# A change to a kernel

A Trainium2 kernel in Tile. Each change is traced through the code before it is run; then its result is given, and at the end why.

## The inputs

From the reference program:

~~~python
D_MODEL = 1024
BATCH = 1
SEQ = 2048
DEPTH = 1
HEAD_DIM = 64
D_MIX = D_MODEL
RG_WIDTH = 3 * D_MIX // 8
HG_WIDTH = 3 * D_MIX // 8
SC_WIDTH = D_MIX - RG_WIDTH - HG_WIDTH
RG_HEADS = RG_WIDTH // HEAD_DIM
HG_HEADS = HG_WIDTH // HEAD_DIM
RG_CONV = 4
SC_CONV = 3
FFN_CONV = 3
RG_C = 8.0
HG_CHUNK = 64
D_FF = 2816
PLE_DIM = 256
EPS = 1e-6
PROJ_SIZES = [RG_WIDTH, RG_WIDTH,
              HG_WIDTH, HG_WIDTH, HG_WIDTH, HG_WIDTH,
              SC_WIDTH, SC_WIDTH, SC_WIDTH]
N_PROJ = sum(PROJ_SIZES)
PROJ_SPLITS = [int(s) for s in np.cumsum(PROJ_SIZES)[:-1]]
kernel_name = 'hymba_style_rglru_hgrn2_shortconv_hybrid'
_drawn_inputs = setup_inputs
def setup_inputs(seed: int = 0) -> dict:
    key = jax.random.key(seed)
    ks = jax.random.split(key, 24)
    n = jax.random.normal
    f32 = jnp.float32
    u = jax.random.uniform(ks[10], (DEPTH, RG_WIDTH), f32, 0.9, 0.999)
    a0 = u ** (1.0 / RG_C)
    rg_lambda = jnp.log(a0) - jnp.log1p(-a0)
    return {
        'x': n(ks[0], (BATCH, SEQ, D_MODEL), f32),
        'p': n(ks[1], (DEPTH, BATCH, SEQ, PLE_DIM), f32),
        'norm_mix_gain': 1.0 + 0.02 * n(ks[2], (DEPTH, D_MODEL), f32),
        'w_in': n(ks[3], (DEPTH, D_MODEL, N_PROJ), f32) * D_MODEL ** -0.5,
        'rg_conv_w': n(ks[4], (DEPTH, RG_CONV, RG_WIDTH), f32) * RG_CONV ** -0.5,
        'rg_conv_b': 0.01 * n(ks[5], (DEPTH, RG_WIDTH), f32),
        'rg_w_r': n(ks[6], (DEPTH, RG_HEADS, HEAD_DIM, HEAD_DIM), f32) * HEAD_DIM ** -0.5,
        'rg_b_r': 0.01 * n(ks[7], (DEPTH, RG_HEADS, HEAD_DIM), f32),
        'rg_w_i': n(ks[8], (DEPTH, RG_HEADS, HEAD_DIM, HEAD_DIM), f32) * HEAD_DIM ** -0.5,
        'rg_b_i': 0.01 * n(ks[9], (DEPTH, RG_HEADS, HEAD_DIM), f32),
        'rg_lambda': rg_lambda,
        'hg_lower_bounds': 0.1 * n(ks[11], (DEPTH, HG_WIDTH), f32),
        'sc_conv_w': n(ks[12], (DEPTH, SC_CONV, SC_WIDTH), f32) * SC_CONV ** -0.5,
        'mix_out_gain': 1.0 + 0.02 * n(ks[13], (DEPTH, D_MIX), f32),
        'w_out': n(ks[14], (DEPTH, D_MIX, D_MODEL), f32) * D_MIX ** -0.5,
        'norm_ffn_gain': 1.0 + 0.02 * n(ks[15], (DEPTH, D_MODEL), f32),
        'ffn_w_up': n(ks[16], (DEPTH, D_MODEL, 2 * D_FF), f32) * D_MODEL ** -0.5,
        'ffn_conv_w': n(ks[17], (DEPTH, FFN_CONV, 2 * D_FF), f32) * FFN_CONV ** -0.5,
        'ffn_w_down': n(ks[18], (DEPTH, D_FF, D_MODEL), f32) * D_FF ** -0.5,
        'ple_w_proj': n(ks[19], (DEPTH, PLE_DIM, D_MODEL), f32) * PLE_DIM ** -0.5,
        'ple_w_gate': n(ks[20], (DEPTH, D_MODEL, D_MODEL), f32) * D_MODEL ** -0.5,
        'final_norm_gain': 1.0 + 0.02 * n(ks[21], (D_MODEL,), f32),
    }
def setup_inputs(seed=0):
    import zlib
    import numpy as np
    out = dict(_drawn_inputs(seed))
    spreads = {}
    factors = {'rg_b_r': 23.712,
     'rg_b_i': 8.0,
     'mix_out_gain': 4.031,
     'norm_ffn_gain': 5.063,
     'final_norm_gain': 7.536}
    for name, (base, spread) in spreads.items():
        noise = np.random.default_rng([zlib.crc32(name.encode()), seed]).standard_normal(out[name].shape)
        drawn = base * np.exp(spread * noise) if base else spread * noise
        out[name] = __import__('jax').numpy.asarray(drawn.astype(out[name].dtype))
    for name, factor in factors.items():
        out[name] = (out[name] * factor).astype(out[name].dtype)
    return out
~~~

## The kernel

This version passes the check below.

~~~python
from contextlib import ExitStack
import numpy as np
import concourse.bass as bass
import concourse.tile as tile
from concourse import mybir
from concourse._compat import with_exitstack
F32 = mybir.dt.float32
F32R = mybir.dt.float32r
I32 = mybir.dt.int32
AF = mybir.ActivationFunctionType
ALU = mybir.AluOpType
AX = mybir.AxisListType
P = 128
SEQ = 2048
NH = 2
TH = SEQ // NH
CH = 512
NC = TH // CH
D = 1024
KD = D // P
DFF = 2816
NJ = DFF // P
PLE = 256
NP = PLE // P
EPS = 1e-6
C = 64
NL = 6
JG = 4
VCOLS = [("g1", 8), ("g2", 8), ("g3", 8), ("gm", 8), ("rcw", 12), ("rcb", 3), ("rbr", 3), ("rbi", 3),
         ("lam", 3), ("hlb", 3), ("scw", 6), ("fcw", 132)]
VOFF = {}
NV = 0
for _n, _w in VCOLS:
    VOFF[_n] = NV
    NV += _w
KIDENT, KONES, KBLK = 0, 128, 256
NK = 384
@with_exitstack
def trunk(ctx, tc, xT, pT, w_in, w_out, w_up, w_down, w_pp, w_pg, wr_bd, wi_bd, vecs, consts, masks, out):
    nc = tc.nc
    cp = ctx.enter_context(tc.tile_pool(name="cp", bufs=1))
    wp = ctx.enter_context(tc.tile_pool(name="wp", bufs=3))
    bp = ctx.enter_context(tc.tile_pool(name="bp", bufs=34))
    sp = ctx.enter_context(tc.tile_pool(name="sp", bufs=4))
    mm = ctx.enter_context(tc.tile_pool(name="mm", bufs=2, space=bass.MemoryType.PSUM))
    sm = ctx.enter_context(tc.tile_pool(name="sm", bufs=4, space=bass.MemoryType.PSUM))
    ACT = nc.scalar.activation
    TT = nc.vector.tensor_tensor
    TS = nc.vector.tensor_scalar
    STT = nc.vector.scalar_tensor_tensor
    MUL, ADD, SUB = ALU.mult, ALU.add, ALU.subtract
    MM = nc.tensor.matmul
    uid = [0]
    last_act = [None]
    def nm(s):
        uid[0] += 1
        return f"{s}_{uid[0]}"
    def t4(name="t4", dt=F32):
        return bp.tile([P, TH], dt, tag="b", name=nm(name))
    def split_chunk(src, name, eng=None):
        t = t4(name, F32R)
        split(t[:, :CH], t[:, CH:], src, eng)
        return t
    def t2(name="t2"):
        return sp.tile([P, CH], F32, tag="t2", name=nm(name))
    def ps2(name="ps2"):
        return mm.tile([P, TH], F32, tag="mm", name=nm(name))
    def ps1(n=CH, name="ps1"):
        return sm.tile([P, n], F32, tag="sm", name=nm(name))
    def cks(c):
        return slice(c * CH, (c + 1) * CH)
    wlist = []
    def ffn_order():
        ev = []
        groups = [list(range(j0, min(j0 + JG, NJ))) for j0 in range(0, NJ, JG)]
        for gi, js in enumerate(groups):
            for i, j in enumerate(js):
                ev.append(("up", j, None))
                if gi > 0 and i == (0 if gi < len(groups) - 1 else len(js) - 1):
                    ev.append(("down", gi - 1, groups[gi - 1]))
        ev.append(("down", len(groups) - 1, groups[-1]))
        return ev
    def kc(w):
        return w.rearrange("p k c -> p (k c)")
    IN_UNITS = [9, 6, 12, 15, 10, 7, 13, 16, 11, 8, 14, 17, 0, 3, 1, 4, 2, 5, 20, 22, 18, 21, 23, 19]
    for _ in range(NH):
        wlist += [kc(w_in[m]) for m in IN_UNITS]
        wlist += [kc(w_out[m]) for _ in range(NC) for m in range(KD)]
        for ev, i, js in ffn_order():
            if ev == "up":
                wlist += [kc(w_up[i]), kc(w_up[NJ + i])]
            else:
                per = KD // len(js)
                for m0 in range(0, KD, per):
                    wlist.append(w_down[m0 : m0 + per, :, js[0] : js[-1] + 1, :].rearrange("m p j c -> p m (j c)"))
        wlist += [kc(w_pg[m]) for _ in range(NC) for m in range(KD)]
    wq = []
    wpos = [0]
    def w_issue():
        if wpos[0] >= len(wlist):
            return
        src = wlist[wpos[0]]
        wpos[0] += 1
        w = wp.tile([P, 2, D], F32R, tag="w", name=nm("w"))
        raw = wp.tile([P, D], F32, tag="wr", name=nm("wr"), bufs=2)
        dst = raw
        if len(src.shape) == 3:
            dst = dst.rearrange("p (a b) -> p a b", b=src.shape[2])
        nc.sync.dma_start(dst, src)
        split(w[:, 0, :], w[:, 1, :], raw)
        wq.append(w)
    def w_next(ahead=2):
        while len(wq) <= ahead and wpos[0] < len(wlist):
            w_issue()
        return wq.pop(0)
    def split(hi, lo, src, eng=None):
        last_act[0] = ACT(hi, src, AF.Copy)
        (eng or nc.vector).tensor_tensor(lo, src, hi.bitcast(F32), op=SUB)
    def wsl(w, k):
        return w[:, 0, k * P : (k + 1) * P], w[:, 1, k * P : (k + 1) * P]
    def mm3(ps, wk, rk, start, stop):
        MM(ps, wk[0], rk[0], start=start, stop=False)
        MM(ps, wk[0], rk[1], start=False, stop=False)
        MM(ps, wk[1], rk[0], start=False, stop=stop)
    def hsl(t):
        return t[:, :CH], t[:, CH:]
    def proj_gen(ps, w, hs, order=None, k0=0, k1=KD):
        order = order or list(range(KD))
        for i in range(k0, k1):
            k = order[i]
            mm3(ps, wsl(w, k), hsl(hs[k]), i == 0, i == len(order) - 1)
            yield
    def run(g):
        for _ in g:
            pass
    kt = cp.tile([P, NK], F32, name="kt")
    ident = kt[:, KIDENT : KIDENT + P]
    onecol = kt[:, KONES : KONES + 1]
    blk = kt[:, KBLK : KBLK + P]
    vt = cp.tile([P, NV], F32, name="vt")
    def vec(name, i):
        o = VOFF[name] + i
        return vt[:, o : o + 1]
    epsc = cp.tile([P, 1], F32, name="epsc")
    class Norm:
        def __init__(self):
            self.sqs = []
        def add(self, src, last=False, big=False):
            sq = t4("sq")[:, :CH] if big else t2("sq")
            ACT(sq, src, AF.Square)
            if self.sqs and not last:
                TT(self.sqs[0], self.sqs[0], sq, op=ADD)
            else:
                self.sqs.append(sq)
        def rstd(self):
            pm = ps1(4, "pm")
            n = len(self.sqs)
            for t in range(4):
                for i, sq in enumerate(self.sqs):
                    MM(pm[:, t : t + 1], sq[:, t * P : (t + 1) * P], onecol, start=i == 0, stop=i == n - 1)
            v = sp.tile([P, 16], F32, tag="tiny", name=nm("v"), bufs=4)
            m, r, s, u = (v[:, 4 * i : 4 * i + 4] for i in range(4))
            TS(m, pm, 1.0 / D, EPS, op0=MUL, op1=ADD)
            ACT(s, m, AF.Sqrt)
            nc.vector.reciprocal(r, s)
            TT(u, r, r, op=MUL)
            TT(u, u, m, op=MUL)
            TS(u, u, -0.5, 1.5, op0=MUL, op1=ADD)
            TT(r, r, u, op=MUL)
            self.r = r
        def bcast(self):
            pr = ps1(name="pr")
            for t in range(4):
                MM(pr[:, t * P : (t + 1) * P], self.r[:, t : t + 1].to_broadcast([P, P]), ident, start=True, stop=True)
            return pr
    def head_norm(y, gain, scale=1.0):
        sq = t4("sqh")
        ACT(sq, y, AF.Square, scale=scale)
        yield
        for c in range(NC):
            pm = ps1(name="pmh")
            MM(pm, blk, sq[:, cks(c)], start=True, stop=True)
            ACT(sq[:, cks(c)], pm, AF.Ln, bias=epsc)
        ACT(sq, sq, AF.Exp, scale=-0.5)
        STT(y, y, gain, sq, op0=MUL, op1=MUL)
    ms = cp.tile([P, 64], F32, name="ms")
    nc.vector.memset(ms, 0.0)
    lam = vt[:, VOFF["lam"] : VOFF["lam"] + 3]
    c_neg, c_y, c_s, c_s2, c_p, nc8, pc8 = (ms[:, 3 * i : 3 * i + 3] for i in range(7))
    lbw, lbs, hlb, hom = (ms[:, 24 + 3 * i : 27 + 3 * i] for i in range(4))
    g8 = ms[:, 40:43]
    def derived():
        TS(c_neg, lam, -1.0, None, op0=MUL)
        TT(c_y, lam, c_neg, op=ALU.min)
        ACT(c_y, c_y, AF.Exp)
        hl = vt[:, VOFF["hlb"] : VOFF["hlb"] + 3]
        TT(lbw, hl, hl, op=SUB)
        ACT(lbw, lbw, AF.Exp)
        nc.vector.reciprocal(lbs, lbw)
        TT(lbw, lbw, lbs, op=MUL)
        TT(hlb, lbw, lbw, op=SUB)
        TS(hom, hlb, -1.0, 1.0, op0=MUL, op1=ADD)
        TS(c_s, c_y, 2.0, None, op0=ADD)
        nc.vector.reciprocal(c_s2, c_s)
        TT(c_s, c_y, c_s2, op=MUL)
        TT(c_s2, c_s, c_s, op=MUL)
        nc.vector.memset(c_p, 1.0 / 17)
        for i in (15, 13, 11, 9, 7, 5, 3, 1):
            TT(c_p, c_p, c_s2, op=MUL)
            TS(c_p, c_p, 1.0 / i, None, op0=ADD)
        TT(c_p, c_p, c_s, op=MUL)
        TS(c_neg, c_neg, 0.0, None, op0=ALU.max)
        STT(c_p, c_p, 2.0, c_neg, op0=MUL, op1=ADD)
        TS(pc8, c_p, 8.0, None, op0=MUL)
        TS(nc8, c_p, -8.0, None, op0=MUL)
        TS(g8, vt[:, VOFF["gm"] + 3 : VOFF["gm"] + 6], 0.125, None, op0=MUL)
    rgw = cp.tile([P, 2, 3, P], F32, name="rgw")
    mk = cp.tile([P, NL, C], I32, name="mk")
    utail = cp.tile([P, 3, 3], F32, name="utail")
    ctail = cp.tile([P, 2, 2], F32, name="ctail")
    ftail = cp.tile([P, 2 * NJ, 2], F32, name="ftail")
    hcar = cp.tile([P, 3], F32, name="hcar")
    scar = cp.tile([P, 3, C], F32, name="scar")
    def conv(dst, src, taps, bias, tail, first, last):
        n = len(taps)
        if bias is None:
            ACT(dst, src, AF.Copy, scale=taps[0])
        else:
            ACT(dst, src, AF.Identity, scale=taps[0], bias=bias)
        for d in range(1, n):
            STT(dst[:, d:TH], src[:, 0 : TH - d], taps[d], dst[:, d:TH], op0=MUL, op1=ADD)
            if not first:
                STT(dst[:, 0:d], tail[:, n - 1 - d : n - 1], taps[d], dst[:, 0:d], op0=MUL, op1=ADD)
        if not last:
            nc.vector.tensor_copy(tail, src[:, TH - n + 1 : TH])
    def h_apply(dst, xs, gain, pr, pool=()):
        for k in range(KD):
            s = t2("hx")
            STT(s, xs[k], vec(gain, k), pr, op0=MUL, op1=MUL)
            dst[k] = split_chunk(s, "h", nc.gpsimd if k in pool else None)
            yield
    def stats_stream(hf, c):
        n = Norm()
        for k in range(KD):
            s = t2("xs")
            nc.gpsimd.dma_start(s, xT[k, :, hf * TH + c * CH : hf * TH + (c + 1) * CH])
            n.add(s)
        n.rstd()
        return n
    def stats_stream(hf, c):
        n = Norm()
        for k in range(KD):
            s = t2("xs")
            nc.gpsimd.dma_start(s, xT[k, :, hf * TH + c * CH : hf * TH + (c + 1) * CH])
            n.add(s)
        n.rstd()
        return n
    nc.vector.memset(epsc, EPS)
    warm = cp.tile([P, 1], F32, name="warm")
    ACT(warm, epsc, AF.Sqrt)
    h = [[None] * KD for _ in range(NC)]
    x0 = [[], []]
    def x0_load(c):
        for k in range(0, KD, 2):
            t = t4("x0")
            nc.sync.dma_start(t.rearrange("p (k t) -> p k t", k=2), xT[k : k + 2, :, cks(c)].rearrange("k p t -> p k t"))
            x0[c] += [t[:, :CH], t[:, CH:]]
    x0_load(0)
    nc.sync.dma_start(kt, consts)
    w_issue()
    nc.sync.dma_start(vt, vecs)
    x0_load(1)
    w_issue()
    norms = [Norm(), Norm()]
    for k in range(KD):
        norms[0].add(x0[0][k])
    norms[0].rstd()
    for i, _ in enumerate(h_apply(h[0], x0[0], "g1", norms[0].bcast(), (1, 3, 5, 7))):
        norms[1].add(x0[1][i])
    norms[1].rstd()
    for i, _ in enumerate(h_apply(h[1], x0[1], "g1", norms[1].bcast(), (1, 3, 5, 7))):
        pass
    with tc.issue_after(last_act[0].ins):
        derived()
    nc.scalar.dma_start(mk, masks)
    nc.scalar.dma_start(rgw[:, 0], wr_bd)
    nc.scalar.dma_start(rgw[:, 1], wi_bd)
    nc.vector.memset(hcar, 0.0)
    nc.vector.memset(scar, 0.0)
    for hf in range(NH):
        first, last = hf == 0, hf == NH - 1
        T0 = hf * TH
        mx = tc.alloc_tile_pool(name=f"mx{hf}", bufs=1)
        accs, qzs = [], []
        for i in range(NC):
            t = mx.tile([P, 8, P], F32, name=nm("acc"))
            nc.gpsimd.memset(t, 0.0)
            accs.append(t)
        for i in range(2):
            t = mx.tile([P, 8, 2, C], F32, name=nm("qz"))
            nc.gpsimd.memset(t, 0.0)
            qzs.append(t)
        y = [None] * KD
        z = {}
        def hg_f(j, ps):
            f, K = t4("f"), t4("K")
            ACT(f, ps, AF.Sigmoid)
            TS(f, f, hom[:, j : j + 1], hlb[:, j : j + 1], op0=MUL, op1=ADD)
            TS(K, f, -1.0, 1.0, op0=MUL, op1=ADD)
            T = t4("T")
            tl = [f]
            o = 0
            for l in range(NL):
                n = TH >> (l + 1)
                src = tl[-1].rearrange("p (n two) -> p n two", two=2)
                dst = T[:, o : o + n]
                TT(dst, src[:, :, 0], src[:, :, 1], op=MUL)
                tl.append(dst)
                o += n
            z["K", j], z["T", j] = K, tl
        def hg_q(j, ps):
            Q, dv = t4("Q"), t4("dv")
            ACT(Q, ps, AF.Silu)
            TT(dv, Q, z["K", j], op=MUL)
            TT(Q, Q, z["T", j][0], op=MUL)
            z["Q", j], z["dv", j] = Q, dv
        def hg_v(j, ps):
            v = t4("v")
            ACT(v, ps, AF.Copy)
            z["v", j] = v
        def hg_g(j, ps):
            sg = t4("sg")
            ACT(sg, ps, AF.Silu)
            z["sg", j] = sg
        def rg_u(j, ps):
            u = t4("u")
            conv(u, ps, [vec("rcw", j * 4 + 3 - d) for d in range(4)], vec("rcb", j), utail[:, j, :], first, last)
            z["u", j] = u
        def rg_g(j, ps):
            g = t4("ge")
            ACT(g, ps, AF.Gelu_apprx_tanh)
            z["ge", j] = g
        def sc_c(j, ps):
            cc = t4("cc")
            ACT(cc, ps, AF.Copy)
            z["cc", j] = cc
        def sc_v(j, ps):
            cc, yt = z["cc", j], t4("ysc")
            TT(cc, cc, ps, op=MUL)
            conv(yt, cc, [vec("scw", j * 3 + 2 - d) for d in range(3)], None, ctail[:, j, :], first, last)
            z["y", j] = yt
        def sc_b(j, ps):
            TT(z["y", j], z["y", j], ps, op=MUL)
        EVAC = [(9, hg_f), (6, hg_q), (12, hg_v), (15, hg_g), (0, rg_u), (3, rg_g), (20, sc_c), (22, sc_v), (18, sc_b)]
        def evac(m, ps):
            for b0, fn in EVAC:
                if b0 <= m < b0 + (3 if b0 < 18 else 2):
                    fn(m - b0, ps)
        done = [0]
        def gemm():
            ws, pss = [w_next(), w_next()], [ps2("pz"), ps2("pz")]
            for c in range(NC):
                for i in range(2):
                    yield from proj_gen(pss[i][:, cks(c)], ws[i], h[c])
                    if c == NC - 1:
                        evac(IN_UNITS[i], pss[i])
                        done[0] += 1
            for m in IN_UNITS[2:]:
                w, ps = w_next(), ps2("pz")
                for c in range(NC):
                    yield from proj_gen(ps[:, cks(c)], w, h[c])
                evac(m, ps)
                done[0] += 1
        G = gemm()
        def fill(n):
            for _ in range(n):
                if next(G, 1) == 1:
                    return
        def fill_to(units):
            while done[0] < units and next(G, 1) is None:
                pass
        def weave(chain, units, steps):
            quanta = (units - done[0]) * NC * KD
            i = 0
            for _ in chain:
                i += 1
                fill(max(0, round(quanta * i / steps) - round(quanta * (i - 1) / steps)))
            fill_to(units)
        def hg_chain(j):
            K, Q, dv, v, tl = (z[n, j] for n in ("K", "Q", "dv", "v", "T"))
            for c in range(NC):
                pd = ps1(name="pd")
                MM(pd, blk, dv[:, cks(c)], start=True, stop=True)
                STT(dv[:, cks(c)], v[:, cks(c)], 64.0, pd, op0=MUL, op1=MUL)
            for l in range(NL):
                hb = 1 << l
                n = TH // (2 * hb)
                qz = qzs[l % 2]
                Kv = K.rearrange("p (n two h) -> p n two h", two=2, h=hb)
                Qv = Q.rearrange("p (n two h) -> p n two h", two=2, h=hb)
                Tv = tl[l].rearrange("p (n two) -> p n two", two=2)
                for hd in range(2):
                    rows = slice(hd * C, (hd + 1) * C)
                    ACT(qz[rows, :, hd, :].rearrange("p a (n h) -> p a n h", h=hb),
                        Q[rows, :].rearrange("p (a n two h) -> p a n two h", a=8, two=2, h=hb)[:, :, :, 1, :], AF.Copy)
                TT(Qv[:, :, 1, :], Qv[:, :, 1, :], Tv[:, :, 0:1].to_broadcast([P, n, hb]), op=MUL)
                yield
                pls = []
                for c in range(NC):
                    pl = ps1(name="pl")
                    for t in range(4):
                        tk = c * CH + t * P
                        MM(pl[:, t * P : (t + 1) * P], K[:, tk : tk + P], qz[:, c * 4 + t].rearrange("p a b -> p (a b)"),
                           start=True, stop=True)
                    pls.append(pl)
                TT(Kv[:, :, 0, :], Kv[:, :, 0, :], Tv[:, :, 1:2].to_broadcast([P, n, hb]), op=MUL)
                for c in range(NC):
                    av = accs[c].rearrange("p a (n two h) -> p a n two h", two=2, h=hb)[:, :, :, 1, :]
                    mv = mk[:, l, :].rearrange("p (n h) -> p n h", h=hb)[:, None, :, :].to_broadcast([P, 8, C // hb, hb])
                    nc.vector.copy_predicated(av, mv, pls[c].rearrange("p (a n h) -> p a n h", a=8, h=hb))
            yield
            prevS = scar[:, j, :]
            for c in range(NC):
                vT, kT = t2("vT"), t2("kT")
                for src, dst in ((v, vT), (K, kT)):
                    pt = ps1(name="pt")
                    for t in range(4):
                        tk = c * CH + t * P
                        nc.tensor.transpose(pt[:, t * P : (t + 1) * P], src[:, tk : tk + P], ident)
                    ACT(dst, pt, AF.Copy)
                yield
                pu = [ps1(4 * C, "pu"), ps1(4 * C, "pu")]
                for n in range(8):
                    t, rows = n // 2, slice((n % 2) * C, (n % 2) * C + C)
                    for hd in range(2):
                        cols = slice(t * P + hd * C, t * P + (hd + 1) * C)
                        MM(pu[n % 2][hd * C : (hd + 1) * C, t * C : (t + 1) * C], kT[rows, cols], vT[rows, cols],
                           start=True, stop=True)
                S = mx.tile([P, 8, C], F32, tag="S", name=nm("S"), bufs=2)
                Sin = []
                for n in range(8):
                    Sin.append(prevS)
                    STT(S[:, n, :], prevS, tl[NL][:, c * 8 + n : c * 8 + n + 1],
                        pu[n % 2][:, (n // 2) * C : (n // 2 + 1) * C], op0=MUL, op1=ADD)
                    prevS = S[:, n, :]
                pi = ps1(name="pi")
                for t in range(4):
                    for hd in range(2):
                        MM(pi[hd * C : (hd + 1) * C, t * P : (t + 1) * P], vT[:, t * P + hd * C : t * P + (hd + 1) * C],
                           accs[c][:, t * 2 + hd, :], start=True, stop=True)
                TT(dv[:, cks(c)], dv[:, cks(c)], pi, op=ADD)
                yield
                po = ps1(name="po")
                for n in range(8):
                    for hd in range(2):
                        rows = slice(hd * C, (hd + 1) * C)
                        MM(po[rows, n * C : (n + 1) * C], Sin[n][rows, :],
                           Q[rows, c * CH + n * C : c * CH + (n + 1) * C], start=True, stop=True)
                TT(dv[:, cks(c)], dv[:, cks(c)], po, op=ADD)
            if not last:
                nc.vector.tensor_copy(scar[:, j, :], prevS)
            yield from head_norm(dv, g8[:, j : j + 1], 0.125)
            TT(dv, dv, z["sg", j], op=MUL)
            y[3 + j] = dv
        def rg_chain(j):
            u = z["u", j]
            gates = [t4("r"), t4("ig")]
            for c in range(NC):
                for gi, bname in ((0, "rbr"), (1, "rbi")):
                    pg = ps1(name="pg")
                    MM(pg, rgw[:, gi, j, :], u[:, cks(c)], start=True, stop=True)
                    ACT(gates[gi][:, cks(c)], pg, AF.Sigmoid, bias=vec(bname, j))
            r, ig = gates
            a = t4("a")
            ACT(a, r, AF.Exp, scale=nc8[:, j : j + 1])
            ACT(r, r, AF.Tanh, scale=pc8[:, j : j + 1])
            TT(u, u, ig, op=MUL)
            yield
            ACT(ig, a, AF.Square)
            STT(r, ig, 1.0, r, op0=ADD, op1=MUL)
            ACT(r, r, AF.Sqrt)
            TT(u, u, r, op=MUL)
            nc.vector.tensor_tensor_scan(u, a, u, 0.0 if first else hcar[:, j : j + 1], op0=MUL, op1=ADD)
            if not last:
                nc.vector.tensor_copy(hcar[:, j : j + 1], u[:, TH - 1 : TH])
            TT(u, u, z["ge", j], op=MUL)
            yield
            yield from head_norm(u, vec("gm", j))
            y[j] = u
        def sc_chain(j):
            yield
            yield from head_norm(z["y", j], vec("gm", 6 + j))
            y[6 + j] = z["y", j]
        fill_to(4)
        weave(hg_chain(0), 8, 12)
        weave(hg_chain(1), 12, 12)
        weave(hg_chain(2), 16, 12)
        weave(rg_chain(0), 18, 3)
        weave(rg_chain(1), 20, 3)
        weave(rg_chain(2), 22, 3)
        weave(sc_chain(0), 24, 2)
        mx.release()
        order = [3, 4, 5, 0, 1, 2, 6, 7]
        ys = [[None] * KD for _ in range(NC)]
        def ysplit(k):
            for c in range(NC):
                ys[c][k] = split_chunk(y[k][:, cks(c)], "ys")
        for k in order[:-1]:
            ysplit(k)
        x = [None] * KD
        h = [[None] * KD for _ in range(NC)]
        def out_evac(c, m, ps, n):
            xr = t2("xr")
            nc.gpsimd.dma_start(xr, xT[m, :, T0 + c * CH : T0 + (c + 1) * CH])
            if c == 0:
                x[m] = t4("x")
            TT(x[m][:, cks(c)], xr, ps, op=ADD)
            n.add(x[m][:, cks(c)], m == KD - 1)
        def h2_apply(c, pr, pool=()):
            return h_apply(h[c], [x[k][:, cks(c)] for k in range(KD)], "g2", pr, pool)
        norms = [Norm(), Norm()]
        happ = iter(())
        for c in range(NC):
            for m0 in range(0, KD, 2):
                ps = ps2("po2")
                pr2 = [ps[:, cks(0)], ps[:, cks(1)]]
                if c == 0 and m0 == 0:
                    chain = sc_chain(1)
                    next(chain)
                    ws = [w_next(), w_next()]
                    g = [proj_gen(pr2[i], ws[i], [ys[c][k] or y[3] for k in range(KD)], order, 0, KD - 1) for i in range(2)]
                    next(chain)
                    run(g[0])
                    run(chain)
                    ysplit(7)
                    run(g[1])
                    for i in range(2):
                        run(proj_gen(pr2[i], ws[i], ys[c], order, KD - 1, KD))
                        out_evac(c, m0 + i, pr2[i], norms[c])
                else:
                    for i in range(2):
                        g = proj_gen(pr2[i], w_next(), ys[c], order)
                        for q, _ in enumerate(g):
                            if q % 4 == 1:
                                next(happ, None)
                        out_evac(c, m0 + i, pr2[i], norms[c])
                        if c == 1 and m0 == 0:
                            if i == 0:
                                norms[0].rstd()
                            else:
                                happ = h2_apply(0, norms[0].bcast())
        run(happ)
        ff = tc.alloc_tile_pool(name=f"ff{hf}", bufs=5)
        acts = {}
        def up(j, head=False):
            ms_ = (j, NJ + j)
            ws, pss = [None] * 2, [None] * 2
            gu = [None] * 2
            def cv(i):
                m = ms_[i]
                t = t4("gu") if i == 0 else ff.tile([P, TH], F32, tag="ff", name=nm("u"))
                conv(t, pss[i], [vec("fcw", m * 3 + 2 - d) for d in range(3)], None, ftail[:, m, :], first, last)
                gu[i] = t
            if head:
                for i in range(2):
                    ws[i], pss[i] = w_next(), ps2("pu2")
                run(proj_gen(pss[0][:, cks(0)], ws[0], h[0]))
                norms[1].rstd()
                run(proj_gen(pss[1][:, cks(0)], ws[1], h[0], None, 0, 4))
                run(h2_apply(1, norms[1].bcast(), (1, 3, 5, 7)))
                run(proj_gen(pss[1][:, cks(0)], ws[1], h[0], None, 4, 8))
                for i in range(2):
                    run(proj_gen(pss[i][:, cks(1)], ws[i], h[1]))
                    cv(i)
            else:
                for i in range(2):
                    ws[i], pss[i] = w_next(), ps2("pu2")
                    for c in range(NC):
                        run(proj_gen(pss[i][:, cks(c)], ws[i], h[c]))
                    cv(i)
            g, u = gu
            ACT(g, g, AF.Silu)
            TT(g, g, u, op=MUL)
            hi, lo = t4("ahi", F32R), t4("alo", F32R)
            split(hi, lo, g)
            acts[j] = (hi, lo)
        xs = [[None] * KD for _ in range(NC)]
        def xsplit(c, k):
            xs[c][k] = split_chunk(x[k][:, cks(c)], "xs")
        def down_one(js, w, mi, m, c):
            n = len(js)
            ps = ps1(name="pdn")
            for i, j in enumerate(js):
                mm3(ps, wsl(w, mi * n + i), [a[:, cks(c)] for a in acts[j]], i == 0, i == n - 1)
            TT(x[m][:, cks(c)], x[m][:, cks(c)], ps, op=ADD)
        def down(js, end):
            per = KD // len(js)
            if not end:
                for m0 in range(0, KD, per):
                    w = w_next()
                    for mi in range(per):
                        for c in range(NC):
                            down_one(js, w, mi, m0 + mi, c)
            else:
                ws = [w_next() for _ in range(KD // per)]
                for c in range(NC):
                    for m in range(KD):
                        down_one(js, ws[m // per], m % per, m, c)
                        xsplit(c, m)
        evs = ffn_order()
        for i, (ev, k, js) in enumerate(evs):
            if ev == "up":
                up(k, i == 0)
            else:
                down(js, i == len(evs) - 1)
            if i == len(evs) // 2 and not last:
                nstats = [stats_stream(hf + 1, c) for c in range(NC)]
        ff.release()
        pl = tc.alloc_tile_pool(name=f"pl{hf}", bufs=1)
        pws = []
        for i in range(2):
            raw = wp.tile([P, D], F32, tag="wr", name=nm("wr"), bufs=2)
            hi, lo = (pl.tile([P, D], F32R, name=nm("pw")) for _ in range(2))
            nc.sync.dma_start(raw.rearrange("p (m a) -> p m a", m=4), w_pp[4 * i : 4 * i + 4].rearrange("m p k c -> p m (k c)"))
            split(hi, lo, raw)
            pws.append((hi, lo))
        def finish(c, n):
            pr = n.bcast()
            for m in range(KD):
                s = t4("o")[:, :CH] if last and c == 1 else pl.tile([P, CH], F32, tag="o", name=nm("o"), bufs=2)
                STT(s, x[m][:, cks(c)], vec("g3", m), pr, op0=MUL, op1=MUL)
                nc.sync.dma_start(out[m, :, T0 + c * CH : T0 + (c + 1) * CH], s)
                yield
        fnorm = [Norm(), Norm()]
        hn = [[None] * KD for _ in range(NC)]
        todo = iter(())
        for c in range(NC):
            raw, phi, plo = t4("pr"), t4("ph", F32R), t4("pl", F32R)
            nc.sync.dma_start(raw.rearrange("p (k t) -> p k t", k=NP), pT[:, :, T0 + c * CH : T0 + (c + 1) * CH].rearrange("k p t -> p k t"))
            split(phi, plo, raw)
            if c == 1 and not last:
                xn = []
                for k in range(KD):
                    t = t4("xn")
                    nc.gpsimd.dma_start(t, xT[k, :, T0 + TH : T0 + 2 * TH])
                    xn.append(t)
                h0 = h_apply(hn[0], [t[:, cks(0)] for t in xn], "g1", nstats[0].bcast(), (1, 3, 5, 7))
            for m in range(KD):
                pp = ps1(name="pp")
                for k in range(NP):
                    wk = [a[:, ((m % 4) * NP + k) * P : ((m % 4) * NP + k + 1) * P] for a in pws[m // 4]]
                    mm3(pp, wk, (phi[:, cks(k)], plo[:, cks(k)]), k == 0, k == NP - 1)
                ps = ps2("pgt")[:, :CH]
                for q, _ in enumerate(proj_gen(ps, w_next(), xs[c])):
                    if q % 4 == 1:
                        next(todo, None)
                g = t2("g")
                ACT(g, ps, AF.Sigmoid)
                TT(g, g, pp, op=MUL)
                TT(x[m][:, cks(c)], x[m][:, cks(c)], g, op=ADD)
                fnorm[c].add(x[m][:, cks(c)], m == KD - 1)
                if c == 1 and m == 0:
                    fnorm[0].rstd()
                if c == 1 and m == 1:
                    todo = zip(finish(0, fnorm[0]), h0 if not last else range(99))
        run(todo)
        if not last:
            run(h_apply(hn[1], [t[:, cks(1)] for t in xn], "g1", nstats[1].bcast(), (1, 3, 5, 7)))
        fnorm[1].rstd()
        run(finish(1, fnorm[1]))
        pl.release()
        h = hn
def _tiles(w, nk):
    k, m = w.shape
    return np.ascontiguousarray(w.reshape(nk, P, m // P, P).transpose(2, 1, 0, 3))
def _cols(v):
    return v.reshape(-1, P).T
def _consts():
    k = np.zeros((P, NK), np.float32)
    k[:, KIDENT : KIDENT + P] = np.eye(P)
    k[:, KONES : KONES + P] = 1.0
    for i in range(2):
        k[i * 64 : i * 64 + 64, KBLK + i * 64 : KBLK + i * 64 + 64] = 1.0 / 64
    s = np.arange(P)[:, None]
    mk = np.zeros((P, NL, C), np.int32)
    for l in range(NL):
        hb = 1 << l
        i = np.arange(C)[None, :]
        t = (i // hb) * 2 * hb + hb + i % hb
        mk[:, l, :] = (s // (2 * hb) == t // (2 * hb)) & (s % (2 * hb) < hb)
    return k, mk
def kernel(**inputs):
    import concourse.bacc as _bacc
    from concourse.bass_utils import run_bass_kernel_spmd as _run
    a = {k: np.asarray(v) for k, v in inputs.items()}
    def blockdiag(w):
        o = np.zeros((P, 3, P), np.float32)
        for i in range(6):
            r = (i % 2) * 64
            o[r : r + 64, i // 2, r : r + 64] = w[0, i]
        return o
    def taps(w):
        n, c = w.shape
        return w.reshape(n, c // P, P).transpose(2, 1, 0).reshape(P, -1)
    parts = {
        "g1": _cols(a["norm_mix_gain"][0]), "g2": _cols(a["norm_ffn_gain"][0]), "g3": _cols(a["final_norm_gain"]),
        "gm": _cols(a["mix_out_gain"][0]), "rcw": taps(a["rg_conv_w"][0]), "rcb": _cols(a["rg_conv_b"][0]),
        "rbr": _cols(a["rg_b_r"][0].reshape(-1)), "rbi": _cols(a["rg_b_i"][0].reshape(-1)),
        "lam": _cols(a["rg_lambda"][0]), "hlb": _cols(a["hg_lower_bounds"][0]), "scw": taps(a["sc_conv_w"][0]),
        "fcw": taps(a["ffn_conv_w"][0]),
    }
    consts, masks = _consts()
    arrs = [
        ("xT", np.ascontiguousarray(a["x"][0].T).reshape(KD, P, SEQ)),
        ("pT", np.ascontiguousarray(a["p"][0, 0].T).reshape(NP, P, SEQ)),
        ("w_in", _tiles(a["w_in"][0], KD)),
        ("w_out", _tiles(a["w_out"][0], KD)),
        ("w_up", _tiles(a["ffn_w_up"][0], KD)),
        ("w_down", _tiles(a["ffn_w_down"][0], NJ)),
        ("w_pp", _tiles(a["ple_w_proj"][0], NP)),
        ("w_pg", _tiles(a["ple_w_gate"][0], KD)),
        ("wr_bd", blockdiag(a["rg_w_r"])),
        ("wi_bd", blockdiag(a["rg_w_i"])),
        ("vecs", np.ascontiguousarray(np.concatenate([parts[n] for n, _ in VCOLS], 1))),
        ("consts", consts),
        ("masks", masks),
    ]
    nc = _bacc.Bacc("TRN2", target_bir_lowering=False, num_devices=1)
    arrays, args = {}, []
    for n, v in arrs:
        arrays["in_" + n] = v
        args.append(nc.dram_tensor("in_" + n, v.shape, mybir.dt.from_np(v.dtype), kind="ExternalInput").ap())
    args.append(nc.dram_tensor("out_y", (KD, P, SEQ), F32, kind="ExternalOutput").ap())
    with tile.TileContext(nc) as tc:
        trunk(tc, *args)
    r = _run(nc, [arrays], core_ids=[0])
    o = r.results[0]["out_y"]
    return np.ascontiguousarray(o.reshape(D, SEQ).T).reshape(1, SEQ, D)
~~~

## The check

Each version is built for the chip and then run in the instruction-level simulator with its race detector on. The run must end, and the outputs must be finite and agree with the reference within bounds. A version can fail by a data race, a semaphore race, a deadlock, NaN or inf, wrong values, a read of memory that it has not written, or a refusal by the build. The simulator fills memory that was never written with NaN and refuses most reads of bytes that still belong to an earlier tile. Tile gives a tile its slot at its first write; tiles of one tag take their slots in the order in which the code first writes them, while other ready work may be reordered; a deadlock over slots is found when the kernel is built.

## Change 1, to the kernel above

~~~diff
--- before.py
+++ after.py
@@ -39,8 +39,8 @@
 def trunk(ctx, tc, xT, pT, w_in, w_out, w_up, w_down, w_pp, w_pg, wr_bd, wi_bd, vecs, consts, masks, out):
     nc = tc.nc
     cp = ctx.enter_context(tc.tile_pool(name="cp", bufs=1))
-    wp = ctx.enter_context(tc.tile_pool(name="wp", bufs=3))
-    bp = ctx.enter_context(tc.tile_pool(name="bp", bufs=34))
+    wp = ctx.enter_context(tc.tile_pool(name="wp", bufs=4))
+    bp = ctx.enter_context(tc.tile_pool(name="bp", bufs=31))
     sp = ctx.enter_context(tc.tile_pool(name="sp", bufs=4))
     mm = ctx.enter_context(tc.tile_pool(name="mm", bufs=2, space=bass.MemoryType.PSUM))
     sm = ctx.enter_context(tc.tile_pool(name="sm", bufs=4, space=bass.MemoryType.PSUM))
@@ -109,7 +109,7 @@
         nc.sync.dma_start(dst, src)
         split(w[:, 0, :], w[:, 1, :], raw)
         wq.append(w)
-    def w_next(ahead=2):
+    def w_next(ahead=3):
         while len(wq) <= ahead and wpos[0] < len(wlist):
             w_issue()
         return wq.pop(0)
~~~

### Trace

1. The hunks.
   - `wp` goes from `bufs=3` to `bufs=4`. Tag "w" is `[P, 2, D]` of 4-byte elements, 8 KiB a slot. Tag "wr" keeps its own `bufs=2`.
   - `bp` goes from 34 to 31 slots. Its only tag is "b", `[P, TH]` fp32, 4 KiB a slot, used by every `t4` and `split_chunk`.
   - `w_next(ahead=2)` becomes `ahead=3`, so one more weight is loaded and split ahead. No shape, PSUM tag or index moves.

2. Space. "w" gains 8192 bytes per partition and "b" loses 3 * 4096 = 12288. The net is 4096 bytes less, so no space refusal can come from here.

3. Weight queue. `while len(wq) <= ahead` fills to 4, then `wq.pop(0)` leaves 3 queued and 1 in use, which is 4 slots. Does a pair such as `ws[i], pss[i] = w_next(), ps2("pu2")`, taken for both i in the `head` case, ask for too much? The second call issues a fifth tile, whose first write waits for the first weight's matmuls. Those need only weights 1 and 2, both written already. The last `down` has 2 columns of acts, `per = 4`, so `ws` again holds two. It closes: the wait is met by earlier work. The order of `wlist` is untouched and `wq.pop(0)` is still first in, first out, so values stay right.

4. "b" in the prologue. `x0_load` makes 4 tiles per chunk, 8 in all; `h_apply` makes 8 per chunk, 16. The peak is at most 24 of 31.

5. "b" in the mixer. `h` holds 16 until `gemm` ends. A head j of the second mixer branch holds f, K, T, Q, dv, v, sg. f dies after level 0, where `tl[0]` is read last. In `weave(hg_chain(1), 12, 12)`, 64 quanta over 12 yields end a unit near yields 3, 6, 9 and 12. At yield 9 the live set is 16 for `h`, `y[3]`, six of head 1 (K, T, Q, dv, v, sg) and six of head 2 (f, K, T, Q, dv, v): 29. The rg chains stay lower: with r, ig and a, `rg_chain(2)` has about 27. Both fit in 31.

6. "b" in the output projection. `ysplit` makes 16 `ys` tiles while the `y` tiles die. `t4("x")` adds 8, making 24. For c = 1, `ys[1]` 8 + `x` 8 + `h[0]` 8 is 24. It fits.

7. "b" in the FFN. Live throughout: `x[m]`, 8 tiles that `down_one` updates in place, and `h[0]` and `h[1]`, 16 tiles read by every `up` to j = 21. That is a base of 24. Each `up` takes `t4("gu")`, then `hi, lo = t4("ahi", F32R), t4("alo", F32R)`; gu is released only after `split(hi, lo, g)` has written lo. Each j keeps 2.
   - up(0): 24 + 3 = 27, then 26.
   - up(1): 29, then 28.
   - up(2): 31, then 30.
   - up(3): gu takes slot 31. ahi would be the 32nd, alo the 33rd.

8. Can a slot come free before ahi of j = 3 is written? `ffn_order` gives up 0, 1, 2, 3, 4, then `("down", 0, [0,1,2,3])`. The acts of j = 0..2 are freed only when `down` has read them for all 8 m and both c. Each of those 16 groups runs `for i, j in enumerate(js)` over j = 3 as well, into a `ps1` tile of tag "sm" with 4 buffers. A group's PSUM tile is not released before its j = 3 products and the `TT` into `x`. So at most 4 groups can start, and the acts of j = 0..2 keep readers pending. `h` waits for `up` 4 to 21, whose gu tiles come later in the same tag. `x` lives past the FFN. gu of j = 3 waits for alo of j = 3. Every one of the 31 holders waits on ahi or alo of j = 3, or on later tiles of the tag. The cycle is closed.

9. Does this count agree with the passing 34? up(3) needs 33, which fits. At up(4), 32 are live, gu is 33 and ahi 34. alo waits, but `down` 0 needs only acts 0..3 and takes no "b" tile, so it can run first and free 8 slots. The count agrees: the least workable number at this point is 33, and 31 falls short by two.

10. The fourth weight slot does not help, since the shortage is in tag "b". The PLE phase and the second half are not reached.

11. Weighing. The weight queue and the space close; the FFN shortage is certain on every schedule, because tiles of one tag get slots in code order. The forecast is a deadlock over slots of "b" at ahi of j = 3 in the first half, found while the kernel is built.

Verdict before the run: it deadlocks (chance of passing: 2 in 100).

### Result

The version deadlocked.

~~~text
DeadlockException: Deadlock detected!
Tile ahi_489_3857 (needed by I-3859, InstActivation from kernel.py::117) is waiting for a slot of tag 'b' of pool 'bp' (bufs=31); all of that tag's slots are held by ahi_459_3485, ahi_469_3609, ahi_479_3733, alo_460_3486, alo_470_3610, alo_480_3734, gu_484_3791, h_393_3062, h_395_3079, h_401_3107, h_403_3124, h_410_3153, h_412_3170, h_418_3198, h_420_3215, h_442_3375, h_444_3380, h_446_3385, h_448_3390, h_450_3395, h_452_3400, h_454_3405, h_456_3410, x_339_2724, x_342_2733, x_348_2770, x_353_2806, x_359_2843, x_364_2879, x_370_2916, x_375_2952.
Tile w_507_4046 (needed by I-4049, InstActivation from kernel.py::117) is waiting for a slot of tag 'w' of pool 'wp' (bufs=4); all of that tag's slots are held by w_485_3796, w_491_3861, w_495_3920, w_501_3985.
Tile wr_520_4169 (needed by I-4170, InstDMACopy from kernel.py::109) is waiting for a slot of tag 'wr' of pool 'wp' (bufs=2); all of that tag's slots are held by wr_508_4047, wr_514_4108.
Tile pdn_509_4051 (needed by I-4052, InstMatmult from kernel.py::122) is waiting for a slot of tag 'sm' of pool 'sm' (bufs=4); all of that tag's slots are held by pdn_503_3990, pdn_504_4004, pdn_505_4018, pdn_506_4032.
If the tiles on a line above must be live at the same time, raise bufs= for their tag or give some of them another tag.
  line 734, in kernel: with tile.TileContext(nc) as tc:
~~~

## Trying a fix

Step 8 found it: ahi_489_3857 waits while six acts tiles (ahi_459 to alo_480), gu_484_3791, sixteen h and eight x hold all 31 slots. The w, wr and pdn lines follow. Without gu, j = 3 needs 24 + 6 + 2 = 32, so pool ff should take gu; 33 slots exceed the space.

~~~diff
--- before.py
+++ after.py
@@ -41,5 +41,5 @@
     cp = ctx.enter_context(tc.tile_pool(name="cp", bufs=1))
     wp = ctx.enter_context(tc.tile_pool(name="wp", bufs=4))
-    bp = ctx.enter_context(tc.tile_pool(name="bp", bufs=31))
+    bp = ctx.enter_context(tc.tile_pool(name="bp", bufs=32))
     sp = ctx.enter_context(tc.tile_pool(name="sp", bufs=4))
     mm = ctx.enter_context(tc.tile_pool(name="mm", bufs=2, space=bass.MemoryType.PSUM))
@@ -559,5 +559,5 @@
             def cv(i):
                 m = ms_[i]
-                t = t4("gu") if i == 0 else ff.tile([P, TH], F32, tag="ff", name=nm("u"))
+                t = ff.tile([P, TH], F32, tag="ff", name=nm("gu" if i == 0 else "u"))
                 conv(t, pss[i], [vec("fcw", m * 3 + 2 - d) for d in range(3)], None, ftail[:, m, :], first, last)
                 gu[i] = t
~~~

Acts 0 to 3 now fit and down 0 can free them. Before down 4, ups 20 and 21 hold four of ff's five tiles. Space equals the passing version's: 8192 bytes more for w, 8192 less for b. The risk is the PLE phase: hn[0] would make 34 live, so two hx tiles wait for the last c = 1 products, leaving one t2 slot beside the norm's sum for g and sq. That closes with no margin. Chance of passing: 88 in 100.

The patched version passed the check.

The pass confirms that 32 slots, with gu in pool `ff`, hold all four act pairs of a group; the patched version was not run on a chip. The patch cures the fault for the check. It gives up one slot of the cut in `bp`, and gu now shares the five "ff" buffers with u. Neither hunk was tested alone, and "33 slots exceed the space" is a count (576 bytes over 208 KiB), which no run tested.

## Why change 1 failed

Tiles of one tag get their slots in code order, and a tile frees its slot only after its last reader. So the resident tiles and every act pair that one `down` multiplies together must fit at once, along with a gu of the same tag. The cut to `bufs=31` broke this. Before the change, 34 slots left one beyond the 33 that `up(3)` needs.

On a chip. The build stops while the instructions are being ordered, so no program exists and nothing reaches a chip.

The trace in hindsight. Steps 7 and 8 decided it and hold: the count of live tiles and the closed wait through `down` are what the message shows. The four held pdn tiles agree with the limit of four started groups in step 8. Step 9's 33 recounts as 24 + 6 + 3, with gu in tag "b"; moving gu out lowers it to the 32 of the patched version. The failed build leaves untested the exact mixer peaks and the PLE phase at 31 slots; the patched version passed through both at 32.

To carry over. When a change lowers `bufs` of a shared tag, count the tiles live across the longest stretch before the consumer that frees them, here a whole group of `JG` act pairs plus the resident x and h, and a gu while it is in that tag. Check too whether that consumer needs a tile still waiting for a slot.
